# A change to a kernel

A Trainium2 kernel in Tile. Each change is traced through the code before it is run; then its result is given, and at the end why.

## The inputs

From the reference program:

~~~python
D_MODEL = 1024
BATCH = 1
SEQ = 256
DEPTH = 2
CTX_LEN = 256
GRID_W = 64
D_MIX = D_MODEL
RW_WIDTH = D_MIX // 2
RW_HEAD = 64
RW_HEADS = RW_WIDTH // RW_HEAD
RW_DECAY_RANK = 64
RW_A_RANK = 64
RW_V_RANK = 32
RW_G_RANK = 128
RW_GN_EPS = 64e-5
GLA_WIDTH = D_MIX - RW_WIDTH
GLA_HEADS = 4
GLA_DV = GLA_WIDTH // GLA_HEADS
GLA_DK = GLA_DV // 2
GLA_KW = GLA_HEADS * GLA_DK
GLA_GATE_RANK = 16
GLA_GATE_NORM = 16.0
GLA_CHUNK = 64
GLA_CONV = 3
GLA_NORM_EPS = 1e-5
D_FF = 2816
N_EXPERTS = 8
TOP_K = 2
N_DENSE = (DEPTH + 1) // 2
N_MOE = DEPTH // 2
NORM_EPS = 1e-6
RW_COLS = 3 * RW_WIDTH + 2 * RW_DECAY_RANK + 2 * RW_A_RANK + RW_G_RANK
GLA_QKV = 2 * GLA_KW + GLA_WIDTH
GLA_COLS = GLA_QKV + GLA_WIDTH + 2 * GLA_GATE_RANK
N_IN = RW_COLS + GLA_COLS
RW_SPLITS = [RW_WIDTH, 2 * RW_WIDTH, 3 * RW_WIDTH, 3 * RW_WIDTH + 2 * RW_DECAY_RANK, 3 * RW_WIDTH + 2 * RW_DECAY_RANK + 2 * RW_A_RANK]
kernel_name = 'hymba_rwkv7_gla_moe_prefix_dit'
~~~

The reference program's inputs, by name, type and shape:

~~~text
x: float32 [1, 256, 1024]
c: float32 [1, 1024]
ctx: float32 [1, 256, 1024]
c_ctx: float32 [1024]
ada_w: float32 [2, 1024, 6144]
ada_b: float32 [2, 6144]
norm_mix_pre: float32 [2, 1024]
norm_mix_post: float32 [2, 1024]
norm_ffn_pre: float32 [2, 1024]
norm_ffn_post: float32 [2, 1024]
w_in: float32 [2, 1024, 3488]
shift_mu: float32 [2, 1920]
rw_w_up: float32 [2, 2, 64, 512]
rw_w0: float32 [2, 2, 512]
rw_a_up: float32 [2, 2, 64, 512]
rw_a0: float32 [2, 2, 512]
rw_k_k: float32 [2, 512]
rw_k_a: float32 [2, 512]
rw_r_k: float32 [2, 8, 64]
rw_g_up: float32 [2, 128, 512]
rw_gn_w: float32 [2, 512]
rw_gn_b: float32 [2, 512]
rw_v_down: float32 [1, 512, 32]
rw_v_up: float32 [1, 32, 512]
rw_v0: float32 [1, 512]
gla_conv: float32 [2, 3, 1024]
gla_a_up: float32 [2, 2, 16, 256]
gla_a_b: float32 [2, 2, 256]
gla_gn_w: float32 [2, 512]
w_out: float32 [2, 1024, 1024]
ffn_w_gate: float32 [1, 1024, 2816]
ffn_w_up: float32 [1, 1024, 2816]
ffn_w_down: float32 [1, 2816, 1024]
moe_router: float32 [1, 1024, 8]
moe_w_gate: float32 [1, 8, 1024, 2816]
moe_w_up: float32 [1, 8, 1024, 2816]
moe_w_down: float32 [1, 8, 2816, 1024]
~~~

## The kernel

This version passes the check below. Parts that the changes do not touch are left out, as marked.

~~~python
import math
from contextlib import ExitStack
import numpy as np
import concourse.bass as bass
from concourse import mybir
F32 = mybir.dt.float32
F32R = mybir.dt.float32r
U32 = mybir.dt.uint32
I32 = mybir.dt.int32
AF = mybir.ActivationFunctionType
ALU = mybir.AluOpType
PSUM = bass.MemoryType.PSUM
X = mybir.AxisListType.X
P = 128
D = 1024
KB = 8
T = 512
DFF = 2816
NE = 8
L2 = 2
C = 64
PIECE = 2048
HALF = 1024
FILL_GLA = 2
RW_ROUNDS, RW_MID, RW_FRONT = 16, (6, 16), (0, 13)
ORDER = ([("gl", b) for b in (12, 2, 0, 4, 5, 3, 1, 6, 7, 8, 9, 10, 11)] +
         [("rw", b) for b in (14, 12, 13, 8, 9, 10, 11, 4, 0, 5, 1, 6, 2, 7, 3)])
FGROUPS = [(0, 8), (8, 15), (15, 22)]
FFN_END = 24 + 24 + 14 + 4 + 22 + 24
SCRATCH = {"vfirst": (P, 4, T), "rx": (P, 8, 256), "nsc": (2, 64, 1024), "tsc": (2, 64, 1024)}
DECAY = -math.exp(-0.5)
VEC = {}
_o = 0
for _n, _w in [("ada_b", 48), ("norm_mix_pre", 8), ("norm_mix_post", 8), ("norm_ffn_pre", 8),
               ("norm_ffn_post", 8), ("shift_mu", 15), ("rw_a0", 8), ("rw_k_k", 4), ("rw_k_a", 4),
               ("rw_r_k", 4), ("rw_gn_w", 4), ("rw_gn_b", 4), ("rw_v0", 4), ("gla_conv", 24), ("gla_gn_w", 4)]:
    VEC[_n] = (_o, _w)
    _o += _w
NVEC = _o
MID = {}
_o = 0
for _n, _w in [("w_up", 1024), ("a_up", 1024), ("g_up", 512)]:
    MID[_n] = (_o, _w)
    _o += _w
NMID = _o
MID2 = {}
_o = 0
for _n, _w in [("gla_up", 512), ("v_down", 128), ("v_up", 512)]:
    MID2[_n] = (_o, _w)
    _o += _w
NMID2 = _o
CST = {}
_o = 0
for _n, _w in [("ident", 128), ("ident2", 64), ("bones", 128), ("rmask", 256), ("tri65", 260), ("tri", 128),
               ("gmask", 256), ("stri", 128), ("iota", 128), ("smask", 6), ("sel", 2), ("eidx", 8), ("eye16", 256)]:
    CST[_n] = (_o, _w)
    _o += _w
NCST = _o
def constants():
    c = np.zeros((P, NCST), np.float32)
    def put(name, a):
        o, w = CST[name]
        c[:, o:o + w] = np.asarray(a, np.float32).reshape(P, w)
# ... lines 64 to 69 left out
    before = [s[:, None] < t[None], s[:, None] > t[None]]
# ... lines 71 to 73 left out
    half = np.stack([q < C, q >= C], 1)[:, :, None]
# ... lines 75 to 77 left out
    same = q[:, None] // C == q[None] // C
# ... lines 79 to 88 left out
def body(tc, nc, A, dbg=None):
    es = ExitStack()
    te, ve, sc, gp, sy = nc.tensor, nc.vector, nc.scalar, nc.gpsimd, nc.sync
    mm = te.matmul
    NR = 3
    cp = es.enter_context(tc.tile_pool(name="cp", bufs=1))
    wp = es.enter_context(tc.tile_pool(name="wp", bufs=2))
    pp = es.enter_context(tc.tile_pool(name="pp", bufs=2, space=PSUM))
    cnt = [0]
    def mark(s):
        if dbg is not None:
            dbg.append((nc.next_id(), s))
    def nm(s):
        cnt[0] += 1
        return f"{s}{cnt[0]}"
    def ps(tag):
        return pp.tile([P, 512], F32, tag=tag, name=nm("ps_" + tag))
    def pool(name, side="left"):
        return tc.tile_pool(name=nm(name), bufs=1, side=side)
    cst = cp.tile([P, NCST], F32, name="cst")
    vec = cp.tile([P, L2 * NVEC], F32, name="vec")
    K16 = cp.tile([P, 4], U32, name="k16")
    cc = cp.tile([P, KB, 2], F32, name="cc")
# ... lines 112 to 115 left out
    def K(name, a=0, b=None):
        o, w = CST[name]
        return cst[:, o + a:o + (w if b is None else b)]
    def V(l, name, a=0, b=None):
        o, w = VEC[name]
        o += l * NVEC
        return vec[:, o + a:o + (w if b is None else b)]
    ident, ident2, bones = K("ident"), K("ident2"), K("bones")
    ones = cp.tile([P, P], F32, name="ones")
    ve.memset(ones, 1.0)
    eps = {}
    for e in (1e-6, 64e-5, 1e-5):
        eps[e] = cp.tile([P, 1], F32, name=nm("eps"))
        ve.memset(eps[e], e)
    def bc(ap, n):
        return bass.AP(tensor=ap.tensor, offset=ap.offset, ap=[*ap.ap, [0, n]])
    def bcm(ap, n):
        a = ap.ap
        return bass.AP(tensor=ap.tensor, offset=ap.offset, ap=[a[0], [0, n], *a[1:]])
    def run(g):
        for _ in g:
            pass
    def where(g):
        while g.gi_yieldfrom is not None:
            g = g.gi_yieldfrom
        return f"{g.gi_code.co_name}:{g.gi_frame.f_lineno}"
    def steps(g, n):
        for _ in range(n):
            if dbg is not None and g.gi_frame is not None:
                dbg.append((nc.next_id(), "~" + where(g)))
            if next(g, g) is g:
                return False
        return True
    def chained(*gens):
        for g in gens:
            yield from g
    def interleave(*gens, fill=None, rate=1):
        gens = list(gens)
        while gens:
            gens = [g for g in gens if steps(g, 1)]
            if fill is not None:
                steps(fill, rate)
    def weave(rounds, *lanes, fill=None, nfill=0):
        lanes = [[g, n, a, e, 0] for g, n, a, e in lanes if g is not None]
        if fill is not None:
            lanes.append([fill, nfill, 0, rounds, 0])
        for i in range(rounds):
            for x in lanes:
                g, n, a, e, done = x
                want = min(n, max(0, math.ceil(n * (i + 1 - a) / (e - a))))
                steps(g, want - done)
                x[4] = max(done, want)
        for x in lanes:
            if x[0] is not fill:
                run(x[0])
    pieces = []
    class Stream:
        def __init__(self):
            self.raw, self.done = [], []
            self.i = 0
            self.sp = None
            self.nhi = 2
            self.limit = 1 << 30
        def load(self, upto):
            while len(self.raw) < min(upto, len(pieces)):
                src, n, split = pieces[len(self.raw)]
                t = wp.tile([P, PIECE], F32, tag="raw", name=nm("raw"), bufs=NR)
                sy.dma_start(t[:, :n], src)
                self.raw.append(t)
        def split(self, upto):
            while len(self.done) < min(upto, 2 * len(pieces)):
# ... lines 187 to 193 left out
                hi = self.sp.tile([P, HALF], F32R, tag="hi", name=nm("hi"), bufs=self.nhi)
                lo = self.sp.tile([P, HALF], F32R, tag="lo", name=nm("lo"), bufs=self.nhi)
# ... lines 196 to 198 left out
        def ahead(self, k, n):
            upto = k + 1
            while upto < min(k + n, self.limit, 2 * len(pieces)) and pieces[k // 2][2] and pieces[upto // 2][2]:
                upto += 1
            self.split(upto)
            self.load(k // 2 + NR)
        def take(self):
            k = self.i
            self.i += 1
            self.split(k + 1)
            r = self.done[k]
            self.done[k] = None
            if k % 2:
                self.raw[k // 2] = None
            return r
        def half(self):
            self.ahead(self.i, 2)
            return self.take()
        def get(self):
            self.ahead(self.i, self.nhi)
            a = self.take()
            b = self.take()
            return (a[0], b[0]), (a[1], b[1])
# ... lines 222 to 243 left out
    W = Stream()
    def dense(out, hl, off, stride, xh, xl, nk, n0, n1):
        hs, ls = hl
        for k in range(nk):
            o = off + k * stride
            h, lo, o = hs[o // HALF], ls[o // HALF], o % HALF
            for j, (w, x) in enumerate(((h, xh), (h, xl), (lo, xh))):
                mm(out, w[:, o:o + P], x[:, k, n0:n1], start=(k == 0 and j == 0), stop=(k == nk - 1 and j == 2))
    def dense_steps(out, w, xh, xl, n0):
        hi, lo = w
        for k in range(KB):
            o = slice(k * P, k * P + P)
            for j, (a, x) in enumerate(((hi, xh), (hi, xl), (lo, xh))):
                mm(out, a[:, o], x[:, k, n0:T], start=(k == 0 and j == 0), stop=(k == KB - 1 and j == 2))
            if k % 2:
                yield
    mods = [cp.tile([P, 48, 2], F32, name=f"mods{l}") for l in range(L2)]
    gsc = [[cp.tile([P, KB, 2], F32, name=f"gsc{l}{i}") for i in range(4)] for l in range(L2)]
    silc = cp.tile([P, KB, 32], F32, name="silc")
    csg = cp.tile([P, KB, 2], F32, name="csg")
# ... lines 264 to 266 left out
    def ada(l, i0, i1, tag="acc"):
        for i in range(i0, i1):
            raw = W.get()[0][0]
            pt = ps(tag)
            for kk in range(2):
                for q in range(4):
                    k = 2 * q + kk
                    mm(pt[32 * q:32 * q + 32, :256], silc[:, k, :], raw[:, k * 256:k * 256 + 256],
                       start=(kk == 0), stop=(kk == 1), tile_position=(0, 32 * q))
            row = wp.tile([P, 256], F32, tag="arow", name=nm("arow"), bufs=2)
            sc.copy(row, pt[:, :256])
            yield
            pt2 = ps(tag)
            for b in range(2):
                mm(pt2[:, 2 * b:2 * b + 2], row[:, b * P:b * P + P], K("sel"), start=True, stop=True)
            ve.tensor_tensor(mods[l][:, 2 * i:2 * i + 2, :], pt2[:, 0:4].rearrange("p (a b) -> p a b", b=2),
                             bc(V(l, "ada_b", 2 * i, 2 * i + 2), 2), ALU.add)
            if i % 4 == 3:
                c = i // 4
                m = mods[l][:, 8 * c:8 * c + 8, :]
                if c in (1, 4):
                    n = V(l, "norm_mix_pre" if c == 1 else "norm_ffn_pre")
                    ve.scalar_tensor_tensor(gsc[l][0 if c == 1 else 2], m, 1.0, bc(n, 2), ALU.add, ALU.mult)
                if c in (2, 5):
                    n = V(l, "norm_mix_post" if c == 2 else "norm_ffn_post")
                    ve.tensor_tensor(gsc[l][1 if c == 2 else 3], m, bc(n, 2), ALU.mult)
            yield
    SEG = [(0, 256, 1), (256, 512, 0)]
    def rstd_of(src, n0, tp, tag="acc"):
        n = T - n0
        pt = ps(tag)
        for k in range(KB):
            sq = tp.tile([P, T], F32, tag="xn", name=nm("nsq"), bufs=2)
            sc.activation(sq[:, :n], src[:, k, n0:T], AF.Square)
            mm(pt[:, :n], ones, sq[:, :n], start=(k == 0), stop=(k == KB - 1))
        r = tp.tile([P, T], F32, tag="rstd", name=nm("rstd"), bufs=1)
        sc.activation(r[:, :n], pt[:, :n], AF.Ln, bias=eps[1e-6], scale=1.0 / D)
        sc.activation(r[:, :n], r[:, :n], AF.Exp, scale=-0.5)
        return r
    def norm_mod(l, which, res, n0, hh, hl, tp, keep=None):
# ... lines 307 to 310 left out
        for k in range(KB):
            xn = tp.tile([P, T], F32, tag="xn", name=nm("xn"), bufs=2)
            ve.tensor_tensor(xn[:, :n], res[:, k, n0:T], r[:, :n], ALU.mult)
            h = keep[:, k, :] if keep is not None else tp.tile([P, T], F32, tag="h", name=nm("h"), bufs=1)
# ... lines 315 to 321 left out
    def add_out(l, which, m, res, n0, tp, dst=None):
        dst = res if dst is None else dst
        n = T - n0
        r = rstd_of(m, n0, tp)
        g = gsc[l][2 * which + 1]
        for k in range(KB):
            t = tp.tile([P, T], F32, tag="xn", name=nm("xn"), bufs=2)
            ve.tensor_tensor(t[:, :n], m[:, k, n0:T], r[:, :n], ALU.mult)
            for (a, b, q) in SEG:
                if a >= n0:
                    ve.scalar_tensor_tensor(dst[:, k, a:b], t[:, a - n0:b - n0], g[:, k, q:q + 1], res[:, k, a:b],
                                            ALU.mult, ALU.add)
    def gla_pair(l, n0, hp, M2, gab, q_, gk, gv, gad, og, tp):
        tb0 = n0 // P
        lg = tp.tile([P, 1024], F32, tag="lg", name=nm("lg")).rearrange("p (b d c) -> p b d c", b=4, d=2)
        vt = tp.tile([P, 4, 2, P], F32, tag="vt", name=nm("vt"))
        gu = M2("gla_up")[0:32, :].rearrange("p (d h c) -> p d h c", d=2, h=2)[:, :, hp, :]
        ga = gab.rearrange("p (d h c) -> p d h c", d=2, h=2)[:, :, hp, :]
        for t2 in range(2):
            z = ps("pa")
# ... lines 342 to 344 left out
            zt = tp.tile([P, 2, 2, P], F32, tag="ta", name=nm("zt"), bufs=2)
            na = tp.tile([P, 2, 2, P], F32, tag="tb", name=nm("na"), bufs=1)
# ... lines 347 to 352 left out
            pt = ps("pa")
# ... lines 354 to 359 left out
        E = tp.tile([P, 1024], F32, tag="E", name=nm("gE")).rearrange("p (d b c s) -> p d b c s", d=2, b=4, c=2)
        Ei = tp.tile([P, 1024], F32, tag="Ei", name=nm("gEi")).rearrange("p (d b c s) -> p d b c s", d=2, b=4, c=2)
        for par in range(2):
            rows = slice(par * C, par * C + C)
            lp_ = ps("pa")
# ... lines 365 to 372 left out
        qd = tp.tile([P, 2, T], F32, tag="qd", name=nm("qd"))
        ki = tp.tile([P, 2, T], F32, tag="ki", name=nm("ki"))
        pl = tp.tile([P, 2, 8], F32, tag="pl", name=nm("pl"))
# ... lines 376 to 381 left out
        ke = tp.tile([P, 1024], F32, tag="lg", name=nm("ke")).rearrange("p (d t) -> p d t", d=2)
# ... lines 383 to 386 left out
        att = tp.tile([P, 1024], F32, tag="E", name=nm("att")).rearrange("p (e b t) -> p e b t", e=2, b=4)
        nb = 4 - tb0
        for e in range(2):
            rows = slice(e * C, e * C + C)
            for d in range(2):
                pt = ps("pa")
# ... lines 393 to 401 left out
                else:
                    t = tp.tile([P, 4, P], F32, tag="ta", name=nm("am"), bufs=2)
# ... lines 404 to 406 left out
        S = [tp.tile([P, 1024], F32, tag=("Ei", "S")[d], name=nm("S")).rearrange("p (c t) -> p c t", c=8) for d in range(2)]
        order = [list(range(8)), [3, 2, 1, 0, 7, 6, 5, 4]]
        for n in range(0, 8, 2):
            pt = ps("pa")
# ... lines 411 to 413 left out
            kt = tp.tile([P, 2, P], F32, tag="kt", name=nm("kt"), bufs=2)
# ... lines 415 to 433 left out
        for e in range(2):
# ... lines 435 to 446 left out
            sq = tp.tile([P, T], F32, tag="ta", name=nm("sq"), bufs=2)
            rs = tp.tile([P, T], F32, tag="tb", name=nm("rs"), bufs=1)
            sc.activation(sq[:, :w], pt[:, :w], AF.Square)
            yield
            pn = ps("pa")
# ... lines 452 to 458 left out
    NB = 16
    nsc, tsc = A["nsc"], A["tsc"]
    def image(t, b, q):
        return bass.AP(tensor=t.tensor, offset=t.offset + (b % 2) * C * 1024 + q * NB * (1024 + 1),
                       ap=[[C, 16], [1024, NB], [1, NB]])
    def rwkv_front(l, b, X, tp):
        p, seg = b // 2, b % 2
        need_y = l == 0 or seg == 1
        M, w0b, a0h, fs, wag, v = X["M"], X["w0b"], X["a0h"], X["fs"], X["wag"], X["v"]
        r, k2 = X["r"][:, p, :], X["k2"][:, p, :, :]
        s0 = seg * 256
        tok = slice(s0, s0 + 256)
        def c4(ap):
            return ap.rearrange("p (c s) -> p c s", s=C)
        z = ps("pa")
        for i in range(2):
            mm(z[:, i * 256:i * 256 + 256], wag[:, 0, s0 + i * P:s0 + i * P + P], M("w_up", p * 256, p * 256 + 256),
               start=True, stop=True)
        sg = tp.tile([P, 2, 256], F32, tag="sg", name=nm("sg"))
        ve.tensor_tensor(sg, z.rearrange("p (b c) -> p b c", b=2), bcm(w0b[:, p * 256:p * 256 + 256], 2), ALU.add)
        sc.activation(sg, sg, AF.Tanh, scale=0.5)
        yield
        az = ps("pa")
        for d in range(2):
            mm(az[:, d * 256:d * 256 + 256], M("a_up", p * 256 + d * P, p * 256 + d * P + P), wag[:, 1, tok],
               start=True, stop=True)
        th = tp.tile([P, 2, 256], F32, tag="th", name=nm("th"))
        ve.tensor_scalar(sg, sg, 1.0, None, ALU.add)
        for d in range(2):
            sc.activation(th[:, d, :], az[:, d * 256:d * 256 + 256], AF.Tanh, scale=0.5,
                          bias=a0h[:, d * 4 + p:d * 4 + p + 1])
        yield
        E = tp.tile([P, 2, 4, 65], F32, tag="E", name=nm("E"))
        Ei = tp.tile([P, 2, 4, C], F32, tag="Ei", name=nm("Ei"))
        F = tp.tile([P, 2, 2, 256], F32, tag="F", name=nm("F"))
        for d in range(2):
            lt = ps("pa")
# ... lines 496 to 498 left out
            j = 4 * d + p
            ve.tensor_scalar(F[:, d], th, fs[:, j:j + 1], fs[:, 8 + j:9 + j], ALU.mult, ALU.add)
            l4 = lt[:, 0:260].rearrange("p (c s) -> p c s", s=65)
            sc.activation(E[:, d], l4, AF.Exp)
            sc.activation(Ei[:, d], l4[:, :, 1:65] if d == 0 else l4[:, :, 0:64], AF.Exp, scale=-1.0)
            yield
        arl = tp.tile([P, 2, 4, 2, C], F32, tag="arl", name=nm("arl"), bufs=3)
        bk = tp.tile([P, 2, 4, 2, C], F32, tag="bk", name=nm("bk"))
        def both(t):
            return bcm(c4(t), 2)
        def shifted(o0, o1):
            return bass.AP(tensor=E.tensor, offset=E.offset + o0, ap=[E.ap[0], [260 + o1 - o0, 2], [65, 4], [1, C]])
        for e in range(2):
            h = slice(e * C, e * C + C)
            gp.tensor_tensor(arl[h, :, :, 0, :], both(k2[:, e, tok])[h], shifted(0, 1)[h], ALU.mult)
        for i in range(2):
            ve.tensor_tensor(F[:, i], F[:, i], bcm(k2[:, i, tok], 2), ALU.mult)
            yield
            ve.tensor_tensor(bk[:, :, :, i, :], F[:, i].rearrange("p d (c s) -> p d c s", s=C), Ei, ALU.mult)
            yield
        if need_y:
            ve.tensor_tensor(arl[:, :, :, 1, :], both(r[:, tok]), shifted(1, 0), ALU.mult)
            yield
        Pt = tp.tile([P, 2, 4], F32, tag="Pt", name=nm("Pt"), bufs=3)
        for d in range(2):
            sc.copy(Pt[:, d, :], E[:, d, :, 64 if d == 0 else 0])
        AX = tp.tile([P, 2, 4, 2, C], F32, tag="AX", name=nm("AX"), bufs=3)
        AY = tp.tile([P, 2, 4, 2, C], F32, tag="AY", name=nm("AY"), bufs=3)
        n = 2 if need_y else 1
        for d in range(2):
            xp, yp = ps("pa"), ps("pa")
            for c in range(4):
                o = slice(c * P, c * P + n * C)
                for h, q in ((slice(0, C), xp), (slice(C, P), yp)):
                    mm(q[:, o], bk[h, d, c].rearrange("p a b -> p (a b)"),
# ... lines 534 to 539 left out
        Nt = tp.tile([P, 4, C], F32, tag="Nt", name=nm("Nt"))
# ... lines 541 to 546 left out
        XT = tp.tile([P, 2, 4, C], F32, tag="XT", name=nm("XT"), bufs=3)
        YT = tp.tile([P, 2, 4, C], F32, tag="YT", name=nm("YT"), bufs=3)
        for d in range(2):
            pt = ps("pa")
# ... lines 551 to 556 left out
        Nl = tp.tile([64, NB, NB], F32, tag="Nl", name=nm("Nl"))
        Tl = tp.tile([64, NB, NB], F32, tag="Tl", name=nm("Tl"))
        tmp = tp.tile([64, NB, NB], F32, tag="Tt", name=nm("Tt"))
# ... lines 560 to 568 left out
        if need_y:
            bt = tp.tile([P, 256], F32, tag="bt", name=nm("bt"))
# ... lines 571 to 575 left out
            if p not in X["bo"]:
                X["bo"][p] = tp.tile([P, T], F32, tag="bo", name=nm("bo"), bufs=2)
            pb = ps("pa")
            mm(pb[:, 0:256], bones, bt, start=True, stop=True)
            ve.tensor_tensor(X["bo"][p][:, tok], pb[:, 0:256], v[:, p, tok], ALU.mult)
        yield
    def rwkv_mid(l, b, X, tp):
        p, seg = b // 2, b % 2
        AX, AY, XT, YT, arl, Pt = X["front"].pop(b)
        v = X["v"]
        s0 = seg * 256
        Q = tp.tile([P, 2, 4, C], F32, tag="Q", name=nm("Q"), bufs=2)
        R = tp.tile([P, 2, 4, C], F32, tag="R", name=nm("R"), bufs=2)
# ... lines 589 to 595 left out
        ux = tp.tile([P, 2, 4, C], F32, tag="ux", name=nm("ux"), bufs=2)
        uy = tp.tile([P, 2, 4, C], F32, tag="uy", name=nm("uy"), bufs=2)
# ... lines 598 to 606 left out
        def prod(le, lo, re, ro):
            a, b = ps("pb"), ps("pb")
            for d in range(2):
                for c in range(4):
                    o = slice((d * 4 + c) * C, (d * 4 + c) * C + C)
                    mm(a[0:C, o], le(d, c), re(d, c), start=True, stop=True)
                    mm(b[C:P, o], lo(d, c), ro(d, c), start=True, stop=True)
            return [t[h].rearrange("p (d c s) -> p d c s", d=2, s=C) for t, h in ((a, slice(0, C)), (b, slice(C, P)))]
        def halves(t, u=None):
            u = t if u is None else u
            return (lambda d, c: (t, u)[d][0:C, d, c, :]), (lambda d, c: (t, u)[d][C:P, d, c, :])
        def cut(x, d):
            return x.rearrange("p c (q m s) -> p c q m s", q=2, m=2)[:, :, :, d, :]
# ... lines 620 to 622 left out
        Ym = tp.tile([P, 2, 4, C], F32, tag="Ym", name=nm("Ym"))
# ... lines 624 to 637 left out
        Ym = tp.tile([P, 2, 4, C], F32, tag="Ym", name=nm("Ym"))
# ... lines 639 to 646 left out
        for d in range(2):
            W = (R, Q)[d]
# ... lines 649 to 654 left out
    def rwkv_chain(l, b, X, tp):
        p, seg = b // 2, b % 2
        AX, AY, XT, YT, ux, uy, Wm, arl, Pt = X["mid"].pop(b)
        need_y = l == 0 or seg == 1
        if seg == 0:
            Sh = tp.tile([P, 2, 4, C], F32, tag="Sh", name=nm("Sh"), bufs=2)
            gp.memset(ux[0:C, :, 0:4:3, :], 0.0)
            gp.memset(uy[C:P, :, 0:4:3, :], 0.0)
        else:
            Sh = X["S"][p]
        def at(t, i, h=slice(0, P), s=None):
            b = t[h]
            st = t.ap[1][0]
            cs = t.ap[2][0]
            return bass.AP(tensor=b.tensor, offset=b.offset + i * cs, ap=[b.ap[0], [st + (3 - 2 * i) * cs, 2], *(
                [[1, C]] if s is None else s)])
        for i in range(4):
# ... lines 672 to 681 left out
            Rs = tp.tile([P, 2, C], F32, tag="Rs", name=nm("Rs"), bufs=2)
# ... lines 683 to 692 left out
            if seg == 0 or i < 3:
# ... lines 694 to 701 left out
                else:
                    X["S"][p] = tp.tile([P, 2, 4, C], F32, tag="Sh", name=nm("Sh"), bufs=2)
# ... lines 704 to 707 left out
                else:
                    t = tp.tile([P, 2, C], F32, tag="tS", name=nm("tS"), bufs=2)
# ... lines 710 to 726 left out
        s0 = seg * 256
        y = X["y"][:, p, s0:s0 + 256]
        sc.copy(y[0:C], a[0:C, 0:256])
        sc.copy(y[C:P], b[C:P, 0:256])
        if seg == 1:
            X["post"].append(p)
    def rwkv_post(l, p, X, tp):
        M, wag = X["M"], X["wag"]
        bo = X["bo"][p]
        n0 = 0 if l == 0 else 256
        n = T - n0
        y = X["y"][:, p, n0:]
        pm = ps("acc")
        mm(pm[:, :n], bones, y, start=True, stop=True)
        dv = tp.tile([P, T], F32, tag="dv", name=nm("dv"))
        sq = tp.tile([P, T], F32, tag="sq", name=nm("sq"))
        ve.scalar_tensor_tensor(dv[:, :n], pm[:, :n], -1.0 / C, y, ALU.mult, ALU.add)
        sc.activation(sq[:, :n], dv[:, :n], AF.Square)
        yield
        pv_ = ps("acc")
        mm(pv_[:, :n], bones, sq[:, :n], start=True, stop=True)
        sc.activation(sq[:, :n], pv_[:, :n], AF.Ln, scale=1.0 / C, bias=eps[64e-5])
        sc.activation(sq[:, :n], sq[:, :n], AF.Exp, scale=-0.5)
        ve.tensor_tensor(dv[:, :n], dv[:, :n], sq[:, :n], ALU.mult)
        yield
        ve.tensor_scalar(dv[:, :n], dv[:, :n], V(l, "rw_gn_w", p, p + 1), V(l, "rw_gn_b", p, p + 1), ALU.mult, ALU.add)
        ve.tensor_tensor(dv[:, :n], dv[:, :n], bo[:, n0:], ALU.add)
        pg = ps("acc")
        mm(pg[:, :n], M("g_up", p * P, p * P + P), wag[:, 2, n0:], start=True, stop=True)
        ve.scalar_tensor_tensor(y, pg[:, :n], 0.5, dv[:, :n], ALU.mult, ALU.mult)
        yield
    def mixing(l, hctx):
        n0 = 0 if l == 0 else 256
# ... lines 760 to 762 left out
        pv = lp.tile([P, 15 * 7 + 32], F32, name=f"pv{l}")
        og = lp.tile([P, 4, T], F32, name=f"og{l}")
        wag = lp.tile([P, 3, T], F32, name=f"wag{l}")
        v = lp.tile([P, 4, T], F32, name=f"v{l}")
        k2 = lp.tile([P, 4, 2, T], F32, name=f"k{l}")
        r = lp.tile([P, 4, T], F32, name=f"r{l}")
# ... lines 769 to 772 left out
        a0h, kah, kac, fs = pv[:, 105:113], pv[:, 113:117], pv[:, 117:121], pv[:, 121:137]
# ... lines 774 to 783 left out
        mid2 = glt.tile([P, NMID2], F32, name=f"mid2{l}")
        gab = glt.tile([P, 512], F32, name=f"gab{l}")
        q_ = glt.tile([P, 2, T], F32, name=f"q{l}")
        gk = glt.tile([P, 2, T], F32, name=f"gk{l}")
        gv = glt.tile([P, 4, T], F32, name=f"gv{l}")
        gad = glt.tile([32, T], F32, name=f"gad{l}")
        gp.dma_start(mid2, A["mid2"][l])
        gp.dma_start(gab, bass.AP(tensor=A["gab"].tensor, offset=l * 512, ap=[[0, P], [1, 512]]))
        def M2(name, a=0, b=None):
            o, w = MID2[name]
            return mid2[:, o + a:o + (w if b is None else b)]
        def shift_mix(pt, b, dst, s0):
            sc.activation(dst[:, s0:], pt[:, s0:], AF.Copy, scale=pv[:, 90 + b:91 + b])
            def acc(o, i, j):
                ve.scalar_tensor_tensor(o, i, pv[:, 15 * j + b:15 * j + b + 1], o, ALU.mult, ALU.add)
# ... lines 799 to 807 left out
        def conv_silu(pt, b, dst, s0):
            w = [V(l, "gla_conv", 8 * j + b, 8 * j + b + 1) for j in range(3)]
            t = hp.tile([P, T], F32, tag="xn", name=nm("cv"), bufs=2)
            sc.activation(t[:, s0:], pt[:, s0:], AF.Copy, scale=w[1])
            t2 = t[:, s0:].rearrange("p (a b) -> p a b", b=256)
            p2 = pt[:, s0:].rearrange("p (a b) -> p a b", b=256)
            ve.scalar_tensor_tensor(t2[:, :, 1:], p2[:, :, :-1], w[0], t2[:, :, 1:], ALU.mult, ALU.add)
            ve.scalar_tensor_tensor(t2[:, :, :-1], p2[:, :, 1:], w[2], t2[:, :, :-1], ALU.mult, ALU.add)
            th = hp.tile([P, T], F32, tag="h", name=nm("th"), bufs=1)
            sc.activation(th[:, s0:], t[:, s0:], AF.Tanh, scale=0.5)
            ve.scalar_tensor_tensor(dst[:, s0:], th[:, s0:], 1.0, t[:, s0:], ALU.add, ALU.mult)
# ... lines 819 to 837 left out
        def residual():
            vt = hp.tile([P, T], F32, tag="h", name="vt", bufs=1)
            pt = ps("pa")
# ... lines 841 to 845 left out
            for i in range(4):
                vf = hp.tile([P, T], F32, tag="xn", name=nm("vf"), bufs=2)
                sy.dma_start(vf, vfirst[:, i, :])
                pt = ps("pa")
                mm(pt, M2("v_up", P * i, P * i + P), vt, start=True, stop=True)
                t = hp.tile([P, T], F32, tag="rstd", name=nm("vs"), bufs=1)
# ... lines 852 to 856 left out
        if l == 1:
            pv0 = hp.tile([P, 4], F32, name="pv0")
# ... lines 859 to 863 left out
        fill = project(ORDER[13:])
# ... lines 865 to 871 left out
        else:
            run(residual())
        gls.close()
        hclose()
        mark(f"rwkv{l}")
        rp = left.enter_context(pool("rp"))
        mid = rp.tile([P, NMID], F32, name=f"mid{l}")
        w0b = rp.tile([P, 1024], F32, name=f"w0b{l}")
        gp.dma_start(mid, A["mid"][l])
        gp.dma_start(w0b, bass.AP(tensor=A["w0"].tensor, offset=l * 1024, ap=[[0, P], [1, 1024]]))
        y = rp.tile([P, 4, T], F32, name=f"y{l}")
        def M(name, a=0, b=None):
            o, w = MID[name]
            return mid[:, o + a:o + (w if b is None else b)]
        def kk_norm():
            for i in range(4):
                s = tp.tile([P, T], F32, tag="dv", name=nm("ks"))
                t = tp.tile([P, T], F32, tag="sq", name=nm("kt"))
                ve.tensor_scalar(s, k2[:, i, 1, :], V(l, "rw_k_k", i, i + 1), None, ALU.mult)
                sc.activation(t, s, AF.Square)
                pt = ps("pa")
                mm(pt, bones, t, start=True, stop=True)
                ve.tensor_scalar(t, pt, 1e-24, None, ALU.max)
                sc.activation(t, t, AF.Ln)
                sc.activation(t, t, AF.Exp, scale=-0.5)
                ve.tensor_tensor(k2[0:C, i, 0, :], s[0:C], t[0:C], ALU.mult)
                sc.copy(k2[C:P, i, 0, :], k2[C:P, i, 1, :])
                ve.tensor_tensor(k2[C:P, i, 1, :], s[C:P], t[C:P], ALU.mult)
                yield
        with pool("rw", "right") as tp:
            S = dict(M=M, w0b=w0b, a0h=a0h, fs=fs, wag=wag, r=r, k2=k2, v=v, y=y,
                     front={}, lanes={}, mid={}, S={}, bo={}, post=[])
            if l == 0:
                z = tp.tile([P, 512], F32, tag="Ym", name="zero")
                gp.memset(z, 0.0)
                for i in range(2):
                    for e in range(2):
                        sy.dma_start(tsc[i, :, e * 512:e * 512 + 512], z[e * C:e * C + C, :])
            run(kk_norm())
            sc.activation(wag[:, 0, :], wag[:, 0, :], AF.Tanh)
            sc.activation(wag[:, 2, n0:], wag[:, 2, n0:], AF.Tanh, scale=0.5)
            ve.tensor_scalar(wag[:, 2, n0:], wag[:, 2, n0:], 1.0, None, ALU.add)
            fill = chained(ada(0, 8, 24), ada(1, 0, 24)) if l == 0 else None
            run(rwkv_front(l, 0, S, tp))
            interleave(rwkv_front(l, 1, S, tp), fill=fill, rate=1)
            run(rwkv_mid(l, 0, S, tp))
            post = None
            for b in range(8):
                front = rwkv_front(l, b + 2, S, tp) if b < 6 else None
                half = rwkv_mid(l, b + 1, S, tp) if b < 7 else None
                chain = rwkv_chain(l, b, S, tp)
                weave(RW_ROUNDS, (chain, 16, 0, RW_ROUNDS), (half, 8, RW_MID[0], RW_MID[1]),
                      (front, 17, RW_FRONT[0], RW_FRONT[1]), (post, 3, 0, RW_ROUNDS), fill=fill, nfill=11)
                post = rwkv_post(l, S["post"].pop(), S, tp) if S["post"] else None
            run(post)
            if fill is not None:
                run(fill)
        return y, og, left
    vfirst = A["vfirst"]
    def out_proj(l, y, og, res, n0, tp):
        mark(f"out{l}")
        n = T - n0
        oh = tp.tile([P, KB, n], F32R, name=nm("oh"))
        ol = tp.tile([P, KB, n], F32R, name=nm("ol"))
        m = tp.tile([P, KB, T], F32, name=nm("m"))
# ... lines 937 to 948 left out
    def ffn(l, res, dst):
        mark("ffn")
        with pool("fh", "right") as hp:
            hh = hp.tile([P, KB, T], F32R, name="fhh")
            hl = hp.tile([P, KB, T], F32R, name="fhl")
            m = hp.tile([P, KB, T], F32, name="fm")
            norm_mod(l, 1, res, 0, hh, hl, hp)
            for g, (a, b) in enumerate(FGROUPS):
                ah, al = [], []
                for i in range(a, b):
# ... lines 959 to 962 left out
                    s = hp.tile([P, T], F32, tag="xn", name=nm("s"), bufs=2)
                    sc.activation(s, pg, AF.Silu)
                    ve.tensor_tensor(s, s, pu, ALU.mult)
                    ah.append(hp.tile([P, T], F32R, tag="ah", name=nm("ah"), bufs=9))
                    al.append(hp.tile([P, T], F32R, tag="al", name=nm("al"), bufs=9))
# ... lines 968 to 982 left out
    def moe(l, res):
        mark("moe")
        n0 = 256
        ms = ExitStack()
        mp = ms.enter_context(pool("mp", "right"))
        acc = mp.tile([P, KB, T], F32, name="macc")
        G = mp.tile([P, 2, NE, P], F32R, name="G")
        GT = mp.tile([P, NE, 256], F32R, name="GT")
        wsl = mp.tile([P, NE], F32, name="wsl")
        th = mp.tile([P, 2, D], F32R, name="tokh")
        tl = mp.tile([P, 2, D], F32R, name="tokl")
        comb = mp.tile([P, 2, NE], F32, name="comb")
        pos = mp.tile([P, 2, NE], F32, name="pos")
        sel = mp.tile([P, 2, NE], F32, name="sel")
        cnti = mp.tile([P, NE + 1], I32, name="cnti")
        with pool("mh", "right") as hp:
            h = hp.tile([P, KB, 256], F32, name="mh")
            rt = hp.tile([P, KB, NE], F32, name="router")
            gp.dma_start(rt, A["router"])
            norm_mod(l, 1, res, n0, None, None, hp, keep=h)
            lg = hp.tile([P, 2, NE], F32, name="lg")
# ... lines 1004 to 1011 left out
                    pt = ps("pa")
# ... lines 1013 to 1019 left out
            for i in range(2):
                m_ = hp.tile([P, 2], F32, name=nm("m"))
                s_ = hp.tile([P, 2, NE], F32, name=nm("s"))
                f_ = hp.tile([P, 2], F32, name=nm("f"))
                o_ = hp.tile([P, 2, NE], F32, name=nm("o"))
# ... lines 1025 to 1031 left out
                if i == 0:
                    l2 = hp.tile([P, 2, NE], F32, name="lg2")
                    ve.scalar_tensor_tensor(l2, o_, -3.0e38, lg, ALU.mult, ALU.add)
                    lg = l2
            e2 = hp.tile([P, 2], F32, name="e2")
            w1 = hp.tile([P, 2], F32, name="w1")
            t_ = hp.tile([P, 2, NE], F32, name="t_")
# ... lines 1039 to 1054 left out
            cf = hp.tile([P, NE + 1], F32, name="cf")
# ... lines 1056 to 1058 left out
        def slots(e, base, gt, g, w, tp):
            gf = [tp.tile([P, P], F32, tag="gf", name=nm("gf"), bufs=4) for _ in range(2)]
            for tb in range(2):
                if base:
                    p_ = tp.tile([P, 1], F32, tag="p_", name=nm("p_"), bufs=2)
# ... lines 1064 to 1068 left out
            pt = ps("pa")
# ... lines 1070 to 1072 left out
            pw = ps("pa")
# ... lines 1074 to 1076 left out
        def gather(e, g, tp, n=2):
            out = []
            for x, nme in ((th, "gh"), (tl, "gl")):
                o = tp.tile([P, KB, P], F32R, tag=nme, name=nm(nme), bufs=n)
                for q in range(2):
                    pt = ps("pa")
# ... lines 1083 to 1092 left out
                pt = ps("pa")
# ... lines 1094 to 1104 left out
        def expert(e, gh, gl, w, gt, tp, get, first):
            pd = [ps("pc"), ps("pc")]
            for c in range(11):
# ... lines 1108 to 1116 left out
                s = tp.tile([P, 256], F32, tag="es", name=nm("es"), bufs=2)
# ... lines 1118 to 1122 left out
                a_h = tp.tile([P, 256], F32R, tag="eah", name=nm("eah"), bufs=2)
                a_l = tp.tile([P, 256], F32R, tag="eal", name=nm("eal"), bufs=2)
# ... lines 1125 to 1133 left out
            yh = tp.tile([P, D], F32R, tag="yh", name=nm("yh"), bufs=1)
            yl = tp.tile([P, D], F32R, tag="yl", name=nm("yl"), bufs=1)
# ... lines 1136 to 1150 left out
        with tc.If(over > P):
            with pool("mo", "right") as tp:
                for e in range(NE):
                    ce = nc.values_load(cnti[0:1, e:e + 1], min_val=0, max_val=256)
                    with tc.If(ce > P):
                        g2 = tp.tile([P, 2, P], F32R, tag="g2", name=nm("g2"))
                        gt2 = tp.tile([P, 256], F32R, tag="gt2", name=nm("gt2"))
                        w2 = tp.tile([P, 1], F32, tag="w2", name=nm("w2"))
# ... lines 1159 to 1161 left out
                        def get():
                            t = tp.tile([P, PIECE], F32, tag="oraw", name=nm("oraw"), bufs=1)
                            sy.dma_start(t, A["moe"][e, i_[0]])
                            i_[0] += 1
                            hs, ls = [], []
                            for a in range(0, PIECE, PIECE // 2):
                                b = a + PIECE // 2
                                hs.append(tp.tile([P, PIECE // 2], F32R, tag="ohi", name=nm("ohi"), bufs=2))
                                ls.append(tp.tile([P, PIECE // 2], F32R, tag="olo", name=nm("olo"), bufs=2))
                                sc.copy(hs[-1], t[:, a:b])
                                ve.tensor_tensor(ls[-1], t[:, a:b], hs[-1], ALU.subtract)
                            return hs, ls
# ... lines 1174 to 1177 left out
    with tc.manual_schedule():
        state = {}
        def h_first(l):
# ... lines 1181 to 1184 left out
            hh = hp.tile([P, KB, T], F32R, name="hh0")
            hl = hp.tile([P, KB, T], F32R, name="hl0")
            with pool("ra") as ra:
                res = ra.tile([P, KB, T], F32, name="res0")
# ... lines 1189 to 1191 left out
            def close():
                hs.close()
                sp.close()
# ... lines 1195 to 1198 left out
        res = rb.tile([P, KB, T], F32, name="res")
# ... lines 1200 to 1208 left out
        res1 = ls.enter_context(pool("ra")).tile([P, KB, T], F32, name="res1")
# ... lines 1210 to 1212 left out
        def h_second(l):
# ... lines 1214 to 1219 left out
            hh = hp.tile([P, KB, T], F32R, name="hh1")
            hl = hp.tile([P, KB, T], F32R, name="hl1")
# ... lines 1222 to 1225 left out
            def close():
                hs.close()
                sp.close()
# ... lines 1229 to 1232 left out
        res = rb.tile([P, KB, T], F32, name="res")
# ... lines 1234 to 1246 left out
def pack(i):
    a = {n: np.asarray(x) for n, x in i.items()}
    def feat(x):
        return np.swapaxes(x.reshape(*x.shape[:-1], -1, P), -1, -2)
    def blocks(w):
        k, m = w.shape[-2:]
        w = w.reshape(*w.shape[:-2], k // P, P, m // P, P)
        return np.swapaxes(w, -4, -2)
    c = np.ascontiguousarray
    o = {}
    xc = np.concatenate([a["ctx"][0], a["x"][0]], 0)
    o["xc"] = c(xc.T.reshape(KB, P, T).transpose(1, 0, 2))
    o["cc"] = c(np.stack([feat(a["c"][0]), feat(a["c_ctx"])], -1))
    src = dict(a, rw_r_k=a["rw_r_k"].reshape(L2, 512), rw_v0=np.concatenate([np.zeros_like(a["rw_v0"]), a["rw_v0"]], 0))
    vec = [feat(src[n].reshape(L2, -1)) for n in VEC]
    o["vec"] = c(np.concatenate(vec, -1).transpose(1, 0, 2).reshape(P, L2 * NVEC))
    mid = np.zeros((L2, P, NMID), np.float32)
    mid2 = np.zeros((L2, P, NMID2), np.float32)
    def put(dst, at, n, x):
        s, w = at[n]
        dst[:x.shape[0], s:s + w] = x.reshape(x.shape[0], w)
    for l in range(L2):
        for n in ("w_up", "a_up"):
            x = np.zeros((2, C, 4, 2, P), np.float32)
            for d in range(2):
                x[d, :, :, d, :] = a["rw_" + n][l, d].reshape(C, 4, P)
            put(mid[l], MID, n, x.reshape(P, 1024))
        put(mid[l], MID, "g_up", a["rw_g_up"][l])
        g = np.zeros((32, 512), np.float32)
        g[:16, :256], g[16:, 256:] = a["gla_a_up"][l]
        put(mid2[l], MID2, "gla_up", g)
    put(mid2[1], MID2, "v_down", a["rw_v_down"][0].reshape(4, P, 32).transpose(1, 0, 2).reshape(P, P))
    put(mid2[1], MID2, "v_up", np.concatenate([a["rw_v_up"][0]] * 4, 0))
    o["mid"], o["mid2"] = mid, mid2
    o["w0"] = c(a["rw_w0"].reshape(L2, 2, 4, P).transpose(0, 2, 1, 3).reshape(L2, 1024))
    o["gab"] = c(a["gla_a_b"].reshape(L2, 512))
    o["ada"] = c(a["ada_w"].reshape(L2, KB, P, 24, 256).transpose(0, 3, 2, 1, 4).reshape(L2, 24, P, PIECE))
    w = a["w_in"]
    w = np.concatenate([w, np.zeros((L2, D, 27 * P + P - w.shape[2]), np.float32)], -1)
    b = blocks(w)
    b = b[:, [n + (15 if k == "gl" else 0) for k, n in ORDER]]
# ... lines 1288 to 1307 left out
def kernel(**inputs):
# ... lines 1309 to 1313 left out
    aps = {n: nc.dram_tensor(n, x.shape, mybir.dt.from_np(x.dtype), kind="ExternalInput").ap() for n, x in arrays.items()}
    for n, s in SCRATCH.items():
        aps[n] = nc.dram_tensor(n, s, F32).ap()
    aps["out"] = nc.dram_tensor("out", (P, KB, 256), F32, kind="ExternalOutput").ap()
# ... lines 1318 to 1323 left out
~~~

## The check

Each version is built for the chip and then run in the instruction-level simulator with its race detector on. The run must end, and the outputs must be finite and agree with the reference within bounds. A version can fail by a data race, a semaphore race, a deadlock, NaN or inf, wrong values, a read of memory that it has not written, or a refusal by the build. The simulator fills memory that was never written with NaN and refuses most reads of bytes that still belong to an earlier tile. Tile gives a tile its slot at its first write; tiles of one tag take their slots in the order in which the code first writes them, while other ready work may be reordered; a deadlock over slots is found when the kernel is built.

## Change 1, to the kernel above

~~~diff
--- before.py
+++ after.py
@@ -22,7 +22,7 @@
 PIECE = 2048
 HALF = 1024
 FILL_GLA = 2
-RW_ROUNDS, RW_MID, RW_FRONT = 16, (6, 16), (0, 13)
+RW_ROUNDS, RW_PAIRS, RW_MID, RW_FRONT = 16, (0, 7), (4, 14), (6, 16)
 ORDER = ([("gl", b) for b in (12, 2, 0, 4, 5, 3, 1, 6, 7, 8, 9, 10, 11)] +
          [("rw", b) for b in (14, 12, 13, 8, 9, 10, 11, 4, 0, 5, 1, 6, 2, 7, 3)])
 FGROUPS = [(0, 8), (8, 15), (15, 22)]
@@ -37,12 +37,6 @@
     VEC[_n] = (_o, _w)
     _o += _w
 NVEC = _o
-MID = {}
-_o = 0
-for _n, _w in [("w_up", 1024), ("a_up", 1024), ("g_up", 512)]:
-    MID[_n] = (_o, _w)
-    _o += _w
-NMID = _o
 MID2 = {}
 _o = 0
 for _n, _w in [("gla_up", 512), ("v_down", 128), ("v_up", 512)]:
@@ -464,7 +458,14 @@
     def rwkv_front(l, b, X, tp):
         p, seg = b // 2, b % 2
         need_y = l == 0 or seg == 1
-        M, w0b, a0h, fs, wag, v = X["M"], X["w0b"], X["a0h"], X["fs"], X["wag"], X["v"]
+        if seg == 0:
+            X["up"][p] = tp.tile([P, 768], F32, tag="up", name=nm("up"), bufs=2)
+            sy.dma_start(X["up"][p][:, 0:512], A["up"][l, p])
+            w0 = A["w0"]
+            sy.dma_start(X["up"][p][:, 512:768], bass.AP(tensor=w0.tensor, offset=w0.offset + (l * 4 + p) * 256,
+                                                         ap=[[0, P], [1, 256]]))
+        up = X["up"][p]
+        a0h, fs, wag = X["a0h"], X["fs"], X["wag"]
         r, k2 = X["r"][:, p, :], X["k2"][:, p, :, :]
         s0 = seg * 256
         tok = slice(s0, s0 + 256)
@@ -472,15 +473,15 @@
             return ap.rearrange("p (c s) -> p c s", s=C)
         z = ps("pa")
         for i in range(2):
-            mm(z[:, i * 256:i * 256 + 256], wag[:, 0, s0 + i * P:s0 + i * P + P], M("w_up", p * 256, p * 256 + 256),
+            mm(z[:, i * 256:i * 256 + 256], wag[:, 0, s0 + i * P:s0 + i * P + P], up[:, 0:256],
                start=True, stop=True)
         sg = tp.tile([P, 2, 256], F32, tag="sg", name=nm("sg"))
-        ve.tensor_tensor(sg, z.rearrange("p (b c) -> p b c", b=2), bcm(w0b[:, p * 256:p * 256 + 256], 2), ALU.add)
+        ve.tensor_tensor(sg, z.rearrange("p (b c) -> p b c", b=2), bcm(up[:, 512:768], 2), ALU.add)
         sc.activation(sg, sg, AF.Tanh, scale=0.5)
         yield
         az = ps("pa")
         for d in range(2):
-            mm(az[:, d * 256:d * 256 + 256], M("a_up", p * 256 + d * P, p * 256 + d * P + P), wag[:, 1, tok],
+            mm(az[:, d * 256:d * 256 + 256], up[:, 256 + d * P:256 + d * P + P], wag[:, 1, tok],
                start=True, stop=True)
         th = tp.tile([P, 2, 256], F32, tag="th", name=nm("th"))
         ve.tensor_scalar(sg, sg, 1.0, None, ALU.add)
@@ -502,7 +503,7 @@
             sc.activation(E[:, d], l4, AF.Exp)
             sc.activation(Ei[:, d], l4[:, :, 1:65] if d == 0 else l4[:, :, 0:64], AF.Exp, scale=-1.0)
             yield
-        arl = tp.tile([P, 2, 4, 2, C], F32, tag="arl", name=nm("arl"), bufs=3)
+        arl = tp.tile([P, 2, 4, 2, C], F32, tag="arl", name=nm("arl"), bufs=4)
         bk = tp.tile([P, 2, 4, 2, C], F32, tag="bk", name=nm("bk"))
         def both(t):
             return bcm(c4(t), 2)
@@ -519,9 +520,18 @@
         if need_y:
             ve.tensor_tensor(arl[:, :, :, 1, :], both(r[:, tok]), shifted(1, 0), ALU.mult)
             yield
-        Pt = tp.tile([P, 2, 4], F32, tag="Pt", name=nm("Pt"), bufs=3)
+        Pt = tp.tile([P, 2, 4], F32, tag="Pt", name=nm("Pt"), bufs=4)
         for d in range(2):
             sc.copy(Pt[:, d, :], E[:, d, :, 64 if d == 0 else 0])
+        X["scaled"][b] = (arl, bk, F, Pt)
+        yield
+    def rwkv_pairs(l, b, X, tp):
+        p, seg = b // 2, b % 2
+        need_y = l == 0 or seg == 1
+        r, v = X["r"][:, p, :], X["v"]
+        s0 = seg * 256
+        tok = slice(s0, s0 + 256)
+        arl, bk, F, Pt = X["scaled"].pop(b)
         AX = tp.tile([P, 2, 4, 2, C], F32, tag="AX", name=nm("AX"), bufs=3)
         AY = tp.tile([P, 2, 4, 2, C], F32, tag="AY", name=nm("AY"), bufs=3)
         n = 2 if need_y else 1
@@ -731,7 +741,7 @@
         if seg == 1:
             X["post"].append(p)
     def rwkv_post(l, p, X, tp):
-        M, wag = X["M"], X["wag"]
+        gup, wag = X["gup"], X["wag"]
         bo = X["bo"][p]
         n0 = 0 if l == 0 else 256
         n = T - n0
@@ -752,7 +762,7 @@
         ve.tensor_scalar(dv[:, :n], dv[:, :n], V(l, "rw_gn_w", p, p + 1), V(l, "rw_gn_b", p, p + 1), ALU.mult, ALU.add)
         ve.tensor_tensor(dv[:, :n], dv[:, :n], bo[:, n0:], ALU.add)
         pg = ps("acc")
-        mm(pg[:, :n], M("g_up", p * P, p * P + P), wag[:, 2, n0:], start=True, stop=True)
+        mm(pg[:, :n], gup[:, p * P:p * P + P], wag[:, 2, n0:], start=True, stop=True)
         ve.scalar_tensor_tensor(y, pg[:, :n], 0.5, dv[:, :n], ALU.mult, ALU.mult)
         yield
     def mixing(l, hctx):
@@ -875,14 +885,9 @@
         hclose()
         mark(f"rwkv{l}")
         rp = left.enter_context(pool("rp"))
-        mid = rp.tile([P, NMID], F32, name=f"mid{l}")
-        w0b = rp.tile([P, 1024], F32, name=f"w0b{l}")
-        gp.dma_start(mid, A["mid"][l])
-        gp.dma_start(w0b, bass.AP(tensor=A["w0"].tensor, offset=l * 1024, ap=[[0, P], [1, 1024]]))
+        gup = rp.tile([P, 512], F32, name=f"gup{l}")
+        gp.dma_start(gup, A["gup"][l])
         y = rp.tile([P, 4, T], F32, name=f"y{l}")
-        def M(name, a=0, b=None):
-            o, w = MID[name]
-            return mid[:, o + a:o + (w if b is None else b)]
         def kk_norm():
             for i in range(4):
                 s = tp.tile([P, T], F32, tag="dv", name=nm("ks"))
@@ -899,8 +904,8 @@
                 ve.tensor_tensor(k2[C:P, i, 1, :], s[C:P], t[C:P], ALU.mult)
                 yield
         with pool("rw", "right") as tp:
-            S = dict(M=M, w0b=w0b, a0h=a0h, fs=fs, wag=wag, r=r, k2=k2, v=v, y=y,
-                     front={}, lanes={}, mid={}, S={}, bo={}, post=[])
+            S = dict(gup=gup, a0h=a0h, fs=fs, wag=wag, r=r, k2=k2, v=v, y=y,
+                     up={}, scaled={}, front={}, lanes={}, mid={}, S={}, bo={}, post=[])
             if l == 0:
                 z = tp.tile([P, 512], F32, tag="Ym", name="zero")
                 gp.memset(z, 0.0)
@@ -913,15 +918,16 @@
             ve.tensor_scalar(wag[:, 2, n0:], wag[:, 2, n0:], 1.0, None, ALU.add)
             fill = chained(ada(0, 8, 24), ada(1, 0, 24)) if l == 0 else None
             run(rwkv_front(l, 0, S, tp))
-            interleave(rwkv_front(l, 1, S, tp), fill=fill, rate=1)
-            run(rwkv_mid(l, 0, S, tp))
+            run(rwkv_pairs(l, 0, S, tp))
+            interleave(rwkv_front(l, 1, S, tp), fill=fill)
+            interleave(rwkv_mid(l, 0, S, tp), chained(rwkv_pairs(l, 1, S, tp), rwkv_front(l, 2, S, tp)), fill=fill)
             post = None
             for b in range(8):
-                front = rwkv_front(l, b + 2, S, tp) if b < 6 else None
-                half = rwkv_mid(l, b + 1, S, tp) if b < 7 else None
-                chain = rwkv_chain(l, b, S, tp)
-                weave(RW_ROUNDS, (chain, 16, 0, RW_ROUNDS), (half, 8, RW_MID[0], RW_MID[1]),
-                      (front, 17, RW_FRONT[0], RW_FRONT[1]), (post, 3, 0, RW_ROUNDS), fill=fill, nfill=11)
+                weave(RW_ROUNDS, (rwkv_chain(l, b, S, tp), 16, 0, RW_ROUNDS),
+                      (rwkv_pairs(l, b + 2, S, tp) if b < 6 else None, 7, *RW_PAIRS),
+                      (rwkv_mid(l, b + 1, S, tp) if b < 7 else None, 8, *RW_MID),
+                      (rwkv_front(l, b + 3, S, tp) if b < 5 else None, 10, *RW_FRONT),
+                      (post, 3, 0, RW_ROUNDS), fill=fill, nfill=11)
                 post = rwkv_post(l, S["post"].pop(), S, tp) if S["post"] else None
             run(post)
             if fill is not None:
@@ -1260,24 +1266,22 @@
     src = dict(a, rw_r_k=a["rw_r_k"].reshape(L2, 512), rw_v0=np.concatenate([np.zeros_like(a["rw_v0"]), a["rw_v0"]], 0))
     vec = [feat(src[n].reshape(L2, -1)) for n in VEC]
     o["vec"] = c(np.concatenate(vec, -1).transpose(1, 0, 2).reshape(P, L2 * NVEC))
-    mid = np.zeros((L2, P, NMID), np.float32)
+    up = np.zeros((L2, 4, P, 2, 256), np.float32)
     mid2 = np.zeros((L2, P, NMID2), np.float32)
     def put(dst, at, n, x):
         s, w = at[n]
         dst[:x.shape[0], s:s + w] = x.reshape(x.shape[0], w)
     for l in range(L2):
-        for n in ("w_up", "a_up"):
-            x = np.zeros((2, C, 4, 2, P), np.float32)
+        for j, n in enumerate(("w_up", "a_up")):
             for d in range(2):
-                x[d, :, :, d, :] = a["rw_" + n][l, d].reshape(C, 4, P)
-            put(mid[l], MID, n, x.reshape(P, 1024))
-        put(mid[l], MID, "g_up", a["rw_g_up"][l])
+                up[l, :, d * C:d * C + C, j, d * P:d * P + P] = a["rw_" + n][l, d].reshape(C, 4, P).transpose(1, 0, 2)
         g = np.zeros((32, 512), np.float32)
         g[:16, :256], g[16:, 256:] = a["gla_a_up"][l]
         put(mid2[l], MID2, "gla_up", g)
     put(mid2[1], MID2, "v_down", a["rw_v_down"][0].reshape(4, P, 32).transpose(1, 0, 2).reshape(P, P))
     put(mid2[1], MID2, "v_up", np.concatenate([a["rw_v_up"][0]] * 4, 0))
-    o["mid"], o["mid2"] = mid, mid2
+    o["up"], o["mid2"] = up.reshape(L2, 4, P, 512), mid2
+    o["gup"] = c(a["rw_g_up"])
     o["w0"] = c(a["rw_w0"].reshape(L2, 2, 4, P).transpose(0, 2, 1, 3).reshape(L2, 1024))
     o["gab"] = c(a["gla_a_b"].reshape(L2, 512))
     o["ada"] = c(a["ada_w"].reshape(L2, KB, P, 24, 256).transpose(0, 3, 2, 1, 4).reshape(L2, 24, P, PIECE))
~~~

### Trace

1. Hunks in order.
- Constants: `RW_PAIRS=(0,7)`, `RW_MID=(4,14)`, `RW_FRONT=(6,16)`.
- `MID`/`NMID` removed.
- `rwkv_front`: new tag "up" [P,768], bufs=2, two `sy` DMAs at seg 0. `M` and `w0b` reads become slices of `up`.
- "arl" and "Pt" go to bufs 4.
- The front is cut after `Pt`. `(arl, bk, F, Pt)` pass via `X["scaled"]` to the new `rwkv_pairs`. "bk" and "F" keep the pool's bufs=1.
- `rwkv_post`: `gup` replaces `M("g_up")`.
- `mixing`: `mid` and `w0b` go, `gup` [P,512] is loaded by `gp`. New prologue, four-stage weave.
- `pack`: `up`, `gup` arrays.

2. Values in `up`. The old `M("w_up", p*256, p*256+256)` held, at row d*64+c and column d*128+j, `rw_w_up[l,d][c, p*128+j]`. The new `up[l,p,d*C+c,0,d*P+j]` gets `reshape(C,4,P).transpose(1,0,2)[p,c,j]`, the same element. All indices are integers or slices, so the target is (4,C,P) and fits. Flattened, columns 0:256 are w_up and 256:512 are a_up, so `up[:, 256+d*P:...]` equals the old a_up slice. The w0 offset `(l*4+p)*256` equals `l*1024+p*256`; the last, l=1 and p=3, spans 1792..2048, inside. The stride-0 source is a broadcast, which the Trainium skill's "DMA: Bandwidth & Descriptors" allows on the source side. All 768 columns are written at seg 0 before the first matmul. `gup[l]` is [128,512] as the old `put` required.

3. Slots of "up". b=2p allocates it, and b=2p+1 reads it last (the `az` matmul). Fronts are traced in order 0..7, so tile p+2 comes after every reader of tile p. Two slots are ample.

4. Names. `rwkv_pairs` binds `r, v, tok, p, arl, bk, F, Pt, need_y`. It does not bind `k2`, `E`, `c4` or `both`. Lines 534-539, 541-546, 551-556, 560-568 and 571-575 are left out. `F` and `r` being passed points to `bt` being made from them. Whether `c4` or `k2` appears there is not printed. `v` has no printed use left in the front.

5. Coverage. Fronts: 0, 1, 2 in the prologue, 3..7 at b=0..4. Pairs: 0, 1 in the prologue, 2..7 at b=0..5. Mids: 0, then 1..7 at b=0..6. Each `pop` needs its producer finished. pairs(b+2) pops what front(b+2) stored in the previous weave, which `run(x[0])` completes; mid(b+1) likewise. In the prologue pairs(0) ends before mid(0), and front(1) ends before pairs(1). Front yields: 2+2+4+1+1 = 10, or 9 without `need_y`, matching the lane count 10; old 17 = 9+8 or so, leaving 7 to 8 segments for pairs against count 7. The remainder is at most a short tail.

6. Does front(1) in the prologue overwrite "bk"/"F" too early? `run(rwkv_pairs(l,0))` precedes it. `chained(pairs(1), front(2))` finishes pairs(1) before front(2) writes. Neither has a reader traced after the next tile's write.

7. Does front(b+3) take the single "F" or "bk" slot while pairs(b+2) still has reads to trace? Pairs with n=7, a=0, e=7: want = i+1, seven steps done at round 6. Front with n=10, a=6, e=16: want = i-5. Step 1 falls at round 6 (after the pairs lane), step 2 at round 7, step 3 (first `F` write) at round 8, and the first `bk` write at step 6, round 11. If pairs has exactly seven yields, all its code is traced by round 6, since the printed body ends `ve.tensor_tensor(X["bo"]...)`, `yield`.

8. The count is checked against the old one. The old front lane ran 17 steps. The printed old front had 9 yields up to the `need_y` one; the split adds one yield to the front. With 17 in total for the old function, pairs would hold 17-9 = 8 yields, one more than 7. Then the eighth segment is traced only by the closing `run`, after front(b+3) wrote the new `F` at round 8. The last segment certainly contains the `bo` matmul. If it starts before `bt = tp.tile(...)`, it reads the old `F` after the new `F` write on the vector queue. The new write would need the slot released by a vector instruction queued behind it, and under `manual_schedule` that is a slot cycle. Lane counts are pacing numbers, though: `post` has three yields and count 3, front has 10 and count 10, but the old 17 may overshoot, since `steps` tolerates exhaustion. The yields in 534-575 are left out, so the count of 7 or 8 stays open. The author recounted both lanes, and 10+7 = 17 could equally mean the old function had 16 yields plus the new one.

9. "arl"/"Pt", live from front(k) to chain(k). In trip b: b (chain), b+1, b+2 and b+3 (front) are live, four tiles in four slots. At b=0 arl(3) is the fourth. At b=1 arl(4) reuses the slot of arl(0), whose chain ended in trip 0. AX/AY/XT/YT are written in pairs(b+2) with b and b+1 live, three tiles; AX(b+2) reuses the slot of b-1, already finished.

10. Lanes through DRAM. `image(t,b,q)` alternates on b%2; pairs(b+2) and mid(b+1) use opposite images. "Nl"/"Tl"/"Tt" have one slot. pairs(b+2) now starts at round 0 and reaches them around rounds 5-6, while mid(b+1) starts at round 4 (want = ceil(0.8) = 1). Before, the front's same part came near round 10 with mid starting at 6, so mid's first step preceded it there too, and still does narrowly here. In the prologue mid(0) steps first in each round. How `X["lanes"]` is consumed is left out.

11. "bo", bufs=2. bo(p) is written in pairs(2p), trip 2p-2, now about round 6, and reuses bo(p-2), read by post(p-2). chain(2p-3) appends p-2 in trip 2p-3, so post(p-2) runs in trip 2p-2, the same trip. Post with n=3 over 16 rounds: want = ceil(3(i+1)/16), step 1 at round 0, step 2 at round 5 (18/16), step 3 at round 10 (33/16). The read `ve.tensor_tensor(dv, dv, bo[:, n0:], ALU.add)` is in step 3, round 10.

12. Trip b=2: pairs(4), p=2, seg 0, l=0, `need_y` true. With seven yields, its last step at round 6 writes `X["bo"][2]` on the vector engine. bo(0) and bo(1) hold both slots: bo(1) is wanted by post(1) in trip 4, and bo(0) is read at round 10 of this trip, on the same vector queue behind the write. The old pacing put that write at want 17 = ceil(17(i+1)/13), round 12, or step 16 at round 11, after round 10 either way. Now the write precedes the releasing read, and vector's queue is strict FIFO per the Trainium skill's "PSUM — Partial Sum Buffer". The write also holds a "pa" bank. Tile may reorder ready work, but `manual_schedule` suggests trace order stands. With eight yields the write moves to the closing `run`, after post's step 3 and clear of this cycle, but then step 8's `F` hazard opens.

13. Space: `mid` and `w0b` (14 KiB) go; `up` 6 KiB, `gup` 2 KiB and one more `arl` slot of 4 KiB come, a net fall.

14. Weighing. Data, bounds and space close. With seven segments, a third "bo" tile is written at round 6 of trip 2 while both slots are held and the releasing read is traced later on the same engine; with eight, the "F" slot is at risk the same way. A pass needs the scheduler to slide the stalled write behind post, or an eighth segment that does not touch `F`. The forecast is a slot deadlock found at build.

Verdict before the run: it deadlocks (chance of passing: 24 in 100).

### Result

The version deadlocked.

~~~text
DeadlockException: Deadlock detected!
Tile bo675_3739 (needed by I-3742, InstTensorTensor from kernel.py::590) is waiting for a slot of tag 'bo' of pool 'rw287' (bufs=2); all of that tag's slots are held by bo328_2043, bo488_2791.
Tile ps_pa686_3796 (needed by I-3797, InstMatmult from kernel.py::484) is waiting for a slot of tag 'pa' of pool 'pp' (bufs=2); all of that tag's slots are held by ps_pa676_3740, ps_pa680_3764.
Tile raw709_3897 (needed by I-3898, InstDMACopy from kernel.py::177) is waiting for a slot of tag 'raw' of pool 'wp' (bufs=3); all of that tag's slots are held by raw643_3576, raw662_3656, raw688_3803.
If the tiles on a line above must be live at the same time, raise bufs= for their tag or give some of them another tag.
  line 1322, in kernel: with _tile.TileContext(nc) as tc:
~~~

## Trying a fix

Step 12 found it: bo675_3739 is `X["bo"][2]`, written by I-3742 in trip 2, round 6; the holders are bo(0) and bo(1), and post(0) reads bo(0) at round 10. The 'pa' and 'raw' lines likely follow from that stall. Trip 4 repeats it with post(1) and pairs(6).

~~~diff
--- before.py
+++ after.py
@@ -928,5 +928,5 @@
                       (rwkv_mid(l, b + 1, S, tp) if b < 7 else None, 8, *RW_MID),
                       (rwkv_front(l, b + 3, S, tp) if b < 5 else None, 10, *RW_FRONT),
-                      (post, 3, 0, RW_ROUNDS), fill=fill, nfill=11)
+                      (post, 3, 0, 3), fill=fill, nfill=11)
                 post = rwkv_post(l, S["post"].pop(), S, tp) if S["post"] else None
             run(post)
~~~

Post's three steps now fall in rounds 0, 1 and 2, so its `bo` read is traced before the write by pairs, in trip 4 too. No space is added, where a third `bo` slot would exceed the net saving by 32 bytes. The message puts the `bo` write within seven steps, so `F` is likely read out before round 8. Left-out yields and `pb` use under the new `RW_MID` remain the risk. Chance of passing: 83 in 100.

The patched version passed the check.

The pass confirms a cure by order: post's read of `bo` now precedes the write by pairs. The yields of `rwkv_pairs` are left out, but two runs fix "round 6": the deadlock puts the write in step 7 of pairs or earlier, and the pass before the change puts it after step 15 of the old front, whose code there is step 6 of pairs. Given up is post's spread over the weave, in rounds 0 to 2 more tightly than a write at round 6 needs. The patched version was not run on a chip.

## Why change 1 failed

The slot rule decides: `X["bo"][p]`, with bufs=2, takes the slot of bo(p-2) only after post(p-2) has read it. So that read must be traced ahead of the write, since both stand on the vector queue and `manual_schedule` keeps trace order there.

Before the change the write closed a front paced 17 steps over `RW_FRONT` (0, 13), which had reached only step 15 at round 10, and step 7 of pairs is step 16 of that front, at round 11, after post's read.

On a chip. The build stops while the instructions are being ordered, so no program exists and nothing reaches a chip.

The trace in hindsight. Steps 11 and 12 decided it, and their pacing arithmetic holds: 18/16 gives post's step 2 at round 5, 33/16 its step 3 at round 10.

Steps 4, 8 and 10 rested on left-out lines, and step 12 guessed that `manual_schedule` keeps trace order. The deadlock bears that guess out here, since the read was not moved ahead of the stalled write, and it shows that the `bo` write lies within the seven paced steps, not in the closing `run`. The patched version keeps `RW_PAIRS`, `RW_FRONT` and the single "F" slot, and it passes, so the "F" cycle that step 8 feared does not occur; the doubts on names and lanes close too.

To carry over. When a woven stage is split or moved earlier, list each tag it first writes and compute the round of that write against the round of the last read of the tile whose slot it reuses, including reads in lanes whose pacing the change left alone.
